# Two-layer conditioned encoder with four token mixers and gated feed-forward

A Trainium2 kernel in Tile, and a series of changes to it. Each change is traced through the code, then its result is given.

Each of two layers runs `mixers` (a gated convolution, a gated spatial MLP, latent attention and a short convolution), `out_proj`, `ffn_up` and a second `out_proj`, while the generator `mods` is stepped by `pump()` to compute modulation columns from `w_mod`. Weights arrive by DMA in four rotating `raw` tiles; those of the large products are split into `F32R` parts `hi` and `lo`, so that these products are sums of three matmuls into six `acc` banks. Smaller results go through two `ms` banks and are copied out by the Scalar and Vector engines; the Pool engine does memsets and powers. Tile derives the semaphores from tile accesses, and slots of one tag are handed out in code order. A few manual dependencies in `to_hT` add an order between the modulation columns and the transposes.

## The inputs

The reference program's inputs, by name, type and shape:

~~~text
x: float32 [1, 256, 2048]
c: float32 [1, 2048]
w_mod: float32 [2, 2048, 12288]
b_mod: float32 [2, 12288]
w_in: float32 [2, 2048, 4288]
gmlp_ln_g: float32 [2, 512]
gmlp_ln_b: float32 [2, 512]
gmlp_w_s: float32 [2, 4, 128, 128]
gmlp_b_s: float32 [2, 4, 128]
mla_q_norm: float32 [2, 384]
mla_w_uq: float32 [2, 384, 768]
mla_kv_norm: float32 [2, 256]
mla_w_ukv: float32 [2, 256, 1024]
sconv_w: float32 [2, 3, 512]
conf_w_dw: float32 [2, 31, 512]
conf_b_dw: float32 [2, 512]
conf_ln_g: float32 [2, 512]
conf_ln_b: float32 [2, 512]
w_out: float32 [2, 2048, 2048]
post_mix_g: float32 [2, 2048]
post_mix_b: float32 [2, 2048]
ffn_w_up: float32 [2, 2048, 11264]
ffn_w_conv: float32 [2, 3, 5632]
ffn_b_conv: float32 [2, 5632]
ffn_w_down: float32 [2, 5632, 2048]
post_ffn_g: float32 [2, 2048]
post_ffn_b: float32 [2, 2048]
~~~

## The kernel

This version passes the check below.

~~~python
from contextlib import ExitStack
import concourse.bass as bass
import concourse.tile as tile
from concourse import mybir
from concourse._compat import with_exitstack
F32 = mybir.dt.float32
F32R = mybir.dt.float32r
AF = mybir.ActivationFunctionType
ALU = mybir.AluOpType
AX = mybir.AxisListType
P = 128
D = 2048
S = 256
DEPTH = 2
W_G = 512
KT = D // P
D_FF = 5632
NF = D_FF // P
Q_LORA = 384
KV_LORA = 256
HEADS = 4
IN_COLS = 4288
C_UV, C_Q, C_SB, C_SC, C_AG = 0, 1024, 1728, 2240, 3264
ALPHA = (2.0 * DEPTH) ** 0.25
LN_EPS = 1e-5
RMS_EPS = 1e-6
ATT_SCALE = 192.0 ** -0.5
NEG = -1e30
SHIFT_M, SCALE_M, GATE_M, SHIFT_F, SCALE_F, GATE_F = range(6)
@with_exitstack
def encoder_kernel(ctx: ExitStack, tc: tile.TileContext, A: dict, consts: bass.AP, out: bass.AP):
    nc = tc.nc
    pe, act, dve, pool = nc.tensor, nc.scalar, nc.vector, nc.gpsimd
    keep = ctx.enter_context(tc.tile_pool(name="keep", bufs=1))
    rawp = ctx.enter_context(tc.tile_pool(name="rawp", bufs=4))
    splitp = ctx.enter_context(tc.tile_pool(name="splitp", bufs=2))
    tmpp = ctx.enter_context(tc.tile_pool(name="tmpp", bufs=4))
    smallp = ctx.enter_context(tc.tile_pool(name="smallp", bufs=2))
    accp = ctx.enter_context(tc.tile_pool(name="accp", bufs=6, space=bass.MemoryType.PSUM))
    msp = ctx.enter_context(tc.tile_pool(name="msp", bufs=2, space=bass.MemoryType.PSUM))
    def raw_tile(name):
        return rawp.tile([P, 2048], F32, tag="raw", name=name)
    def tmp_tile(name):
        return tmpp.tile([P, 512], F32, tag="tmp", name=name)
    def ms_tile(name):
        return msp.tile([P, 512], F32, tag="ms", name=name)
    def acc_tile(name):
        return accp.tile([P, 512], F32, tag="acc", name=name)
    def mm(o, lhsT, rhs, start, stop):
        pe.matmul(o, lhsT, rhs, start=start, stop=stop, skip_group_check=True)
    def ident_act(o, i, scale, bias):
        return act.activation(out=o, in_=i, func=AF.Identity, scale=scale, bias=bias)
    cst = keep.tile([P, 1024], F32, name="cst")
    nc.sync.dma_start(out=cst, in_=consts)
    ident = cst[:, 0:128]
    rot = cst[:, 128:256]
    idup = cst[0:64, 256:384]
    rotdup = cst[0:64, 384:512]
    cosT = cst[:, 512:768]
    sinT = cst[:, 768:1024]
    ones = keep.tile([P, P], F32, name="ones")
    pool.memset(ones, 1.0)
    mhalf = keep.tile([P, 4], F32, name="mhalf")
    pool.memset(mhalf, -0.5)
    def power(o, i):
        pool.tensor_tensor(out=o, in0=i, in1=mhalf[:, : i.shape[1]], op=ALU.pow)
    negm = keep.tile([1, 256], F32, name="negm")
    pool.memset(negm, 0.0)
    pool.memset(negm[:, 192:256], NEG)
    indm = keep.tile([1, 128], F32, name="indm")
    pool.memset(indm, 0.0)
    pool.memset(indm[:, 0:64], 1.0)
    X = []
    for t in range(2):
        x_t = keep.tile([P, D], F32, name=f"x{t}")
        X.append(x_t)
    crow = tmp_tile("crow")
    nc.sync.dma_start(out=crow[0:16, 0:128], in_=A["c"].rearrange("o (k p) -> (o k) p", p=P))
    act.activation(out=crow[0:16, 128:256], in_=crow[0:16, 0:128], func=AF.Silu)
    pst = ms_tile("pst_c")
    pe.transpose(pst[:, 0:16], crow[0:16, 128:256], ident[0:16, 0:16])
    cact = keep.tile([P, 16], F32, name="cact")
    dve.tensor_copy(cact, pst[:, 0:16])
    def load_rows(parts, n, dst):
        r = tmp_tile("rows")
        at = 0
        for ap in parts:
            nc.sync.dma_start(out=r[at : at + ap.shape[0], 0:128], in_=ap)
            at += ap.shape[0]
        assert at == n
        ps = ms_tile("ps_rows")
        pe.transpose(ps[:, 0:n], r[0:n, 0:128], ident[0:n, 0:n])
        dve.tensor_copy(dst, ps[:, 0:n])
    def rows(ap):
        if len(ap.shape) == 1:
            return ap.rearrange("(j p) -> j p", p=P)
        return ap.rearrange("k (j p) -> (k j) p", p=P)
    bcol = []
    for l in range(DEPTH):
        b = keep.tile([P, 96], F32, name=f"bcol{l}")
        bcol.append(b)
    load_rows([rows(A["b_mod"][0])], 96, bcol[0])
    for t in range(2):
        nc.sync.dma_start(out=X[t], in_=A["x"][0, t * P : (t + 1) * P, :])
    PM = []
    PF = []
    for l in range(DEPTH):
        pm = keep.tile([P, 153], F32, name=f"pm{l}")
        pf = keep.tile([P, 176], F32, name=f"pf{l}")
        PM.append(pm)
        PF.append(pf)
    def load_params(l):
        if l > 0:
            load_rows([rows(A["b_mod"][l])], 96, bcol[l])
        load_rows([rows(A["conf_w_dw"][l])], 124, PM[l][:, 0:124])
        load_rows(
            [
                rows(A["mla_q_norm"][l]),
                rows(A["mla_kv_norm"][l]),
                rows(A["sconv_w"][l]),
                rows(A["conf_b_dw"][l]),
                rows(A["conf_ln_g"][l]),
                rows(A["conf_ln_b"][l]),
            ],
            29,
            PM[l][:, 124:153],
        )
        wc = rows(A["ffn_w_conv"][l])
        load_rows([wc[0:128]], 128, PF[l][:, 0:128])
        load_rows([wc[128:132], rows(A["ffn_b_conv"][l])], 48, PF[l][:, 128:176])
    MOD, MOD_BY = {}, {}
    data_dep = mybir.DependencyInfo(mybir.DependencyClass.Sync, mybir.DependencyReason.DATA)
    def mod_piece(l, m, c0, width):
        nk = 2048 // width
        acc = tmpp.tile([P, 1024], F32, tag="macc", name="macc", bufs=2)[:, :width]
        first = True
        for u in range(KT // nk):
            raw = raw_tile("wmod")
            r3 = raw.rearrange("p (k c) -> p k c", k=nk)
            nc.sync.dma_start(
                out=r3,
                in_=A["w_mod"][l, u * nk * P : (u + 1) * nk * P, m * D + c0 : m * D + c0 + width].rearrange(
                    "(k p) c -> p k c", p=P
                ),
            )
            for k in range(nk):
                col = cact[:, u * nk + k : u * nk + k + 1]
                if first:
                    dve.tensor_scalar(out=acc, in0=r3[:, k, :], scalar1=col, scalar2=None, op0=ALU.mult)
                    first = False
                else:
                    dve.scalar_tensor_tensor(
                        out=acc, in0=r3[:, k, :], scalar=col, in1=acc, op0=ALU.mult, op1=ALU.add
                    )
            if u < KT // nk - 1:
                yield
        n = width // P
        ps = ms_tile("ps_mod")
        for j in range(n):
            mm(ps[:, j : j + 1], acc[:, j * P : (j + 1) * P], ones[:, 0:1], True, True)
        k0 = c0 // P
        cols = keep.tile([P, n], F32, name=f"mod_{l}_{m}_{c0}")
        done = dve.scalar_tensor_tensor(
            out=cols,
            in0=ps[:, 0:n],
            scalar=0.0 if m in (SHIFT_M, SHIFT_F) else 1.0,
            in1=bcol[l][:, m * KT + k0 : m * KT + k0 + n],
            op0=ALU.add,
            op1=ALU.add,
        )
        for j in range(n):
            MOD[(l, m, k0 + j)] = cols[:, j : j + 1]
            MOD_BY[(l, m, k0 + j)] = done.ins.name
        yield
    def mod_stream(order):
        for l, m in order:
            for c0 in (0, 1024):
                yield from mod_piece(l, m, c0, 1024)
    mods = mod_stream(
        [(0, GATE_M), (0, SHIFT_F), (0, SCALE_F), (0, GATE_F), (1, SHIFT_M), (1, SCALE_M)]
        + [(1, GATE_M), (1, SHIFT_F), (1, SCALE_F), (1, GATE_F)]
    )
    pace = {"rate": 0.0, "credit": 0.0}
    def pump():
        pace["credit"] += pace["rate"]
        while pace["credit"] >= 1.0:
            pace["credit"] -= 1.0
            if next(mods, "end") == "end":
                pace["rate"] = 0.0
                pace["credit"] = 0.0
    def need(l, m):
        while (l, m, KT - 1) not in MOD:
            next(mods)
    def weights(w, k0, nk, c0, width):
        raw = raw_tile("wraw")
        n = nk * width
        nc.sync.dma_start(
            out=raw[:, :n].rearrange("p (k c) -> p k c", k=nk),
            in_=w[k0 * P : (k0 + nk) * P, c0 : c0 + width].rearrange("(k p) c -> p k c", p=P),
        )
        hi = splitp.tile([P, 2048], F32R, tag="whi", name="whi")
        lo = splitp.tile([P, 2048], F32R, tag="wlo", name="wlo")
        act.copy(hi[:, :n], raw[:, :n])
        dve.tensor_tensor(out=lo[:, :n], in0=raw[:, :n], in1=hi[:, :n].bitcast(F32), op=ALU.subtract)
        return hi, lo
    hT_hi = keep.tile([P, KT, S], F32R, name="hT_hi")
    hT_lo = keep.tile([P, KT, S], F32R, name="hT_lo")
    def cm_tile(ps, half, hi, lo, off, kt, first_in_bank, start, stop):
        o = ps[:, half * S : (half + 1) * S]
        wh = hi[:, off : off + P]
        mm(o, wh, hT_hi[:, kt, :], start and first_in_bank, False)
        mm(o, wh, hT_lo[:, kt, :], False, False)
        mm(o, lo[:, off : off + P], hT_hi[:, kt, :], False, stop)
    def in_group(w, c0, width, name, ntm=0, nk=2, between=None):
        ncm = (width - 512 * ntm) // P
        cps = [acc_tile(f"{name}_c{i}") for i in range((ncm + 1) // 2)]
        tps = [[acc_tile(f"{name}_t{t}{i}") for i in range(ntm)] for t in range(2)]
        for u in range(KT // nk):
            if between is not None:
                between(u)
            hi, lo = weights(w, u * nk, nk, c0, width)
            for k in range(nk):
                kt = u * nk + k
                st, sp = kt == 0, kt == KT - 1
                for i in range(ncm):
                    cm_tile(cps[i // 2], i % 2, hi, lo, k * width + i * P, kt, i % 2 == 0, st, sp)
                for i in range(ntm):
                    off = k * width + ncm * P + i * 512
                    for t in range(2):
                        xh = hT_hi[:, kt, t * P : (t + 1) * P]
                        xl = hT_lo[:, kt, t * P : (t + 1) * P]
                        mm(tps[t][i], xh, hi[:, off : off + 512], st, False)
                        mm(tps[t][i], xh, lo[:, off : off + 512], False, False)
                        mm(tps[t][i], xl, hi[:, off : off + 512], False, sp)
            pump()
        return cps, tps
    def rstd_of(stats, name, want_nmr):
        mv = smallp.tile([P, 2], F32, tag="mv", name=f"mv_{name}", bufs=4)
        dve.bn_aggr(out=mv, in_=stats)
        r = smallp.tile([P, 2], F32, tag="rs", name=f"rs_{name}", bufs=4)
        dve.tensor_scalar(out=r[:, 0:1], in0=mv[:, 1:2], scalar1=LN_EPS, scalar2=None, op0=ALU.add)
        power(r[:, 0:1], r[:, 0:1])
        if want_nmr:
            dve.scalar_tensor_tensor(
                out=r[:, 1:2], in0=mv[:, 0:1], scalar=-1.0, in1=r[:, 0:1], op0=ALU.mult, op1=ALU.mult
            )
        return mv, r
    def new_stats(name):
        return smallp.tile([P, 4, 6], F32, tag="stats", name=f"st_{name}", bufs=4)
    def to_hT(t, q, r, l, m_shift, m_scale):
        xn = tmp_tile("xn")
        i = ident_act(xn, X[t][:, q * 512 : (q + 1) * 512], r[:, 0:1], r[:, 1:2])
        for m in (m_shift, m_scale):
            for name in {MOD_BY[(l, m, q * 4 + j)] for j in range(4)}:
                tc.add_manual_dep(i.ins, name, data_dep, reason="PSUM is free for the modulation first")
        ps = ms_tile("ps_xT")
        for j in range(4):
            pe.transpose(ps[:, j * P : (j + 1) * P], xn[:, j * P : (j + 1) * P], ident)
        hf = tmp_tile("hf")
        for j in range(4):
            kt = q * 4 + j
            ident_act(
                hf[:, j * P : (j + 1) * P],
                ps[:, j * P : (j + 1) * P],
                MOD[(l, m_scale, kt)],
                MOD[(l, m_shift, kt)],
            )
        h3 = hf.rearrange("p (j t) -> p j t", j=4)
        dh = hT_hi[:, q * 4 : q * 4 + 4, t * P : (t + 1) * P]
        dl = hT_lo[:, q * 4 : q * 4 + 4, t * P : (t + 1) * P]
        act.copy(dh, h3)
        dve.tensor_tensor(out=dl, in0=h3, in1=dh.bitcast(F32), op=ALU.subtract)
    def gate_tile(l, m):
        g = keep.tile([P, D], F32, tag="gate", name=f"gate_{l}_{m}")
        for q in range(4):
            dg = tmp_tile("dg")
            for j in range(4):
                dve.tensor_scalar(
                    out=dg[:, j * P : (j + 1) * P],
                    in0=ident,
                    scalar1=MOD[(l, m, q * 4 + j)],
                    scalar2=None,
                    op0=ALU.mult,
                )
            ps = ms_tile("ps_gate")
            mm(ps, ones, dg, True, True)
            act.copy(g[:, q * 512 : (q + 1) * 512], ps)
        return g
    def out_proj(l, w, src, order, gate_of, name, post_g, post_b, then):
        nkt = len(order)
        units = nkt // 2
        skew = 2
        stats = [new_stats(f"{name}{t}") for t in range(2)]
        gate = gb = None
        for nh in range(2):
            ps = [[acc_tile(f"{name}_{nh}{t}{i}") for i in range(2)] for t in range(2)]
            tail = []
            def products(t, item):
                hi, lo, ahi, alo, u = item
                for k in range(2):
                    st = u == 0 and k == 0
                    sp = u == units - 1 and k == 1
                    xh = ahi[:, k * S + t * P : k * S + (t + 1) * P]
                    xl = alo[:, k * S + t * P : k * S + (t + 1) * P]
                    for i in range(2):
                        mm(ps[t][i], xh, hi[:, k * 1024 + i * 512 : k * 1024 + (i + 1) * 512], st, False)
                    for i in range(2):
                        mm(ps[t][i], xh, lo[:, k * 1024 + i * 512 : k * 1024 + (i + 1) * 512], False, False)
                    for i in range(2):
                        mm(ps[t][i], xl, hi[:, k * 1024 + i * 512 : k * 1024 + (i + 1) * 512], False, sp)
            def finish(t):
                for i in range(2):
                    q = nh * 2 + i
                    cols = slice(q * 512, (q + 1) * 512)
                    y = tmp_tile("yg")
                    dve.tensor_tensor(out=y, in0=ps[t][i], in1=gate[:, cols], op=ALU.mult)
                    dve.scalar_tensor_tensor(
                        out=X[t][:, cols], in0=X[t][:, cols], scalar=ALPHA, in1=y, op0=ALU.mult, op1=ALU.add
                    )
                    dve.bn_stats(out=stats[t][:, q, :], in_=X[t][:, cols])
            for u in range(units):
                kt = order[2 * u]
                assert order[2 * u + 1] == kt + 1
                hi, lo = weights(w, kt, 2, nh * 1024, 1024)
                s2 = src[:, kt : kt + 2, :]
                ahi = tmpp.tile([P, 512], F32R, tag="ahi", name="ahi", bufs=2)
                alo = tmpp.tile([P, 512], F32R, tag="alo", name="alo", bufs=2)
                a3 = ahi.rearrange("p (k t) -> p k t", k=2)
                act.copy(a3, s2)
                dve.tensor_tensor(
                    out=alo.rearrange("p (k t) -> p k t", k=2), in0=s2, in1=a3.bitcast(F32), op=ALU.subtract
                )
                item = (hi, lo, ahi, alo, u)
                if nh == 1 and u >= units - skew:
                    tail.append(item)
                else:
                    for t in range(2):
                        products(t, item)
                    pump()
            if nh == 0:
                gate = gate_of()
                for t in range(2):
                    finish(t)
                gb = []
                for src_row in (post_g, post_b):
                    r = raw_tile("gb")
                    nc.sync.dma_start(out=r, in_=src_row.partition_broadcast(P))
                    gb.append(r)
            else:
                for t in range(2):
                    for item in tail:
                        products(t, item)
                for t in range(2):
                    finish(t)
                    mv, r = rstd_of(stats[t], f"{name}p{t}", False)
                    st2 = new_stats(f"{name}q{t}")
                    for q in range(4):
                        cols = slice(q * 512, (q + 1) * 512)
                        xs = X[t][:, cols]
                        dve.scalar_tensor_tensor(
                            out=xs, in0=xs, scalar=mv[:, 0:1], in1=gb[0][:, cols], op0=ALU.subtract, op1=ALU.mult
                        )
                        dve.scalar_tensor_tensor(
                            out=xs, in0=xs, scalar=r[:, 0:1], in1=gb[1][:, cols], op0=ALU.mult, op1=ALU.add
                        )
                        if then is None:
                            nc.sync.dma_start(out=out[0, t * P : (t + 1) * P, cols], in_=xs)
                        else:
                            dve.bn_stats(out=st2[:, q, :], in_=xs)
                    if then is not None:
                        _, r2 = rstd_of(st2, f"{name}r{t}", True)
                        then(t, r2)
    def mixers(l, mixp, y, w_in, between):
        pm = PM[l]
        CW = lambda k, j: pm[:, k * 4 + j : k * 4 + j + 1]
        QG = lambda j: pm[:, 124 + j : 125 + j]
        KVG = lambda j: pm[:, 127 + j : 128 + j]
        SW = lambda k, j: pm[:, 129 + k * 4 + j : 130 + k * 4 + j]
        CB = lambda j: pm[:, 141 + j : 142 + j]
        CG = lambda j: pm[:, 145 + j : 146 + j]
        CLB = lambda j: pm[:, 149 + j : 150 + j]
        def slot(name):
            return mixp.tile([P, 1152], F32, tag="slot", name=name)
        cps, _ = in_group(w_in, C_AG, 1024, f"D{l}", between=between)
        pad = slot("padD")[:, :1144].rearrange("p (j s) -> p j s", j=4)
        pool.memset(pad[:, :, 0:30], 0.0)
        for b in range(2):
            sg = tmp_tile("sg")
            act.activation(out=sg, in_=cps[2 + b], func=AF.Sigmoid)
            dve.tensor_tensor(
                out=pad[:, 2 * b : 2 * b + 2, 30:286],
                in0=cps[b].rearrange("p (j s) -> p j s", j=2),
                in1=sg.rearrange("p (j s) -> p j s", j=2),
                op=ALU.mult,
            )
        yd = y[:, 12:16, :]
        for j in range(4):
            ident_act(yd[:, j, :], pad[:, j, 30:286], CW(30, j), CB(j))
            for k in range(30):
                dve.scalar_tensor_tensor(
                    out=yd[:, j, :],
                    in0=pad[:, j, k : k + 256],
                    scalar=CW(k, j),
                    in1=yd[:, j, :],
                    op0=ALU.mult,
                    op1=ALU.add,
                )
        ps = ms_tile("ps_mean")
        for j in range(4):
            mm(ps[:, :S], ones, yd[:, j, :], j == 0, j == 3)
        for j in range(4):
            dve.scalar_tensor_tensor(
                out=yd[:, j, :], in0=ps[:, :S], scalar=-1.0 / W_G, in1=yd[:, j, :], op0=ALU.mult, op1=ALU.add
            )
        sq = [tmp_tile("sqD0"), tmp_tile("sqD1")]
        for b in range(2):
            act.activation(
                out=sq[b].rearrange("p (j s) -> p j s", j=2), in_=yd[:, 2 * b : 2 * b + 2, :], func=AF.Square
            )
        ps = ms_tile("ps_var")
        for t in range(2):
            for j in range(4):
                o = (j % 2) * S + t * P
                mm(ps[:, t : t + 1], sq[j // 2][:, o : o + P], ones[:, 0:1], j == 0, j == 3)
        rd = smallp.tile([P, 4], F32, tag="rd", name="rd")
        dve.tensor_scalar(
            out=rd[:, 0:2], in0=ps[:, 0:2], scalar1=1.0 / W_G, scalar2=LN_EPS, op0=ALU.mult, op1=ALU.add
        )
        power(rd[:, 2:4], rd[:, 0:2])
        dg = tmp_tile("dgD")
        for t in range(2):
            dve.tensor_scalar(
                out=dg[:, t * P : (t + 1) * P], in0=ident, scalar1=rd[:, 2 + t : 3 + t], scalar2=None, op0=ALU.mult
            )
        ps = ms_tile("ps_rD")
        mm(ps[:, :S], ones, dg[:, :S], True, True)
        for j in range(4):
            dve.tensor_tensor(out=yd[:, j, :], in0=yd[:, j, :], in1=ps[:, :S], op=ALU.mult)
        for j in range(4):
            act.activation(out=yd[:, j, :], in_=yd[:, j, :], func=AF.Silu, scale=CG(j), bias=CLB(j))
        cps, tps = in_group(w_in, C_UV, 1024, f"A{l}", ntm=1)
        ga = raw_tile("gmlp")
        nc.sync.dma_start(
            out=ga[:, 0:512].rearrange("p (h j) -> p h j", h=4), in_=A["gmlp_w_s"][l].rearrange("h i j -> i h j")
        )
        nc.sync.dma_start(out=ga[:, 512:1024], in_=A["gmlp_ln_g"][l].partition_broadcast(P))
        nc.sync.dma_start(out=ga[:, 1024:1536], in_=A["gmlp_ln_b"][l].partition_broadcast(P))
        nc.sync.dma_start(
            out=ga[0:1, 1536:2048], in_=A["gmlp_b_s"][l : l + 1].rearrange("o h i -> o (h i)")
        )
        ua = y[:, 0:4, :]
        for b in range(2):
            act.activation(
                out=ua[:, 2 * b : 2 * b + 2, :],
                in_=cps[b].rearrange("p (j s) -> p j s", j=2),
                func=AF.Gelu_apprx_tanh,
            )
        va = slot("va")[:, :1024].rearrange("p (t c) -> p t c", t=2)
        for t in range(2):
            act.activation(out=va[:, t, :], in_=tps[t][0], func=AF.Gelu_apprx_tanh)
        wT = slot("wT")[:, :512].rearrange("p (h i) -> p h i", h=4)
        ps = ms_tile("ps_wT")
        for h in range(4):
            pe.transpose(ps[:, h * P : (h + 1) * P], ga[:, h * P : (h + 1) * P], ident)
        dve.tensor_copy(wT, ps.rearrange("p (h i) -> p h i", h=4))
        pool.memset(wT[64:128, :, 0:64], 0.0)
        for t in range(2):
            st = smallp.tile([P, 1, 6], F32, tag="stA", name="stA")
            dve.bn_stats(out=st[:, 0, :], in_=va[:, t, :])
            mv, r = rstd_of(st, f"A{t}", False)
            dve.scalar_tensor_tensor(
                out=va[:, t, :], in0=va[:, t, :], scalar=mv[:, 0:1], in1=ga[:, 512:1024], op0=ALU.subtract, op1=ALU.mult
            )
            dve.scalar_tensor_tensor(
                out=va[:, t, :], in0=va[:, t, :], scalar=r[:, 0:1], in1=ga[:, 1024:1536], op0=ALU.mult, op1=ALU.add
            )
        for b in range(2):
            ps = ms_tile("ps_mix")
            for hh in range(2):
                h = 2 * b + hh
                for t in range(2):
                    o = ps[:, hh * S + t * P : hh * S + (t + 1) * P]
                    mm(o, va[:, t, h * P : (h + 1) * P], wT[:, h, :], True, False)
                    mm(o, ones[0:1, :], ga[0:1, 1536 + h * P : 1536 + (h + 1) * P], False, True)
            dve.tensor_tensor(
                out=ua[:, 2 * b : 2 * b + 2, :],
                in0=ua[:, 2 * b : 2 * b + 2, :],
                in1=ps.rearrange("p (j s) -> p j s", j=2),
                op=ALU.mult,
            )
        cps, _ = in_group(w_in, C_Q, 768, f"B{l}")
        wq0, wq1, wkv = raw_tile("wq0"), raw_tile("wq1"), raw_tile("wkv")
        WQ = [wq0[:, 0:768], wq0[:, 768:1536], wq1[:, 0:768]]
        for j in range(3):
            wq = A["mla_w_uq"][l, j * P : (j + 1) * P, :].rearrange("p (h c) -> p h c", h=4)
            nc.sync.dma_start(out=WQ[j][:, 0:512].rearrange("p (h c) -> p h c", h=4), in_=wq[:, :, 0:128])
            nc.sync.dma_start(out=WQ[j][:, 512:768].rearrange("p (h c) -> p h c", h=4), in_=wq[:, :, 128:192])
        nc.sync.dma_start(
            out=wkv.rearrange("p (k c) -> p k c", k=2), in_=A["mla_w_ukv"][l].rearrange("(k p) c -> p k c", p=P)
        )
        qg = slot("qg")[:, :768].rearrange("p (j s) -> p j s", j=3)
        kvr = slot("kvr")[:, :768].rearrange("p (j s) -> p j s", j=3)
        bank = [(cps[i // 2], (i % 2) * S) for i in range(6)]
        sq = [tmp_tile("sqB0"), tmp_tile("sqB1"), tmp_tile("sqB2")]
        sqs = []
        for i in range(5):
            ps, o = bank[i]
            s = sq[i // 2][:, (i % 2) * S : (i % 2) * S + S]
            act.activation(out=s, in_=ps[:, o : o + S], func=AF.Square)
            sqs.append(s)
        for j in range(3):
            ps, o = bank[j]
            act.activation(out=qg[:, j, :], in_=ps[:, o : o + S], func=AF.Copy, scale=QG(j))
        for j in range(2):
            ps, o = bank[3 + j]
            dve.tensor_scalar(out=kvr[:, j, :], in0=ps[:, o : o + S], scalar1=KVG(j), scalar2=None, op0=ALU.mult)
        ps, o = bank[5]
        kc, ks = tmp_tile("kc"), None
        dve.tensor_tensor(out=kc[0:64, 0:S], in0=ps[0:64, o : o + S], in1=cosT[0:64, :], op=ALU.mult)
        dve.tensor_tensor(out=kc[0:64, S : 2 * S], in0=ps[0:64, o : o + S], in1=sinT[0:64, :], op=ALU.mult)
        ps = ms_tile("ps_ss")
        for t in range(2):
            for j in range(3):
                mm(ps[:, t : t + 1], sqs[j][:, t * P : (t + 1) * P], ones[:, 0:1], j == 0, j == 2)
            for j in range(2):
                mm(ps[:, 2 + t : 3 + t], sqs[3 + j][:, t * P : (t + 1) * P], ones[:, 0:1], j == 0, j == 1)
        rr = smallp.tile([P, 8], F32, tag="rr", name="rr")
        dve.tensor_scalar(
            out=rr[:, 0:2], in0=ps[:, 0:2], scalar1=1.0 / Q_LORA, scalar2=RMS_EPS, op0=ALU.mult, op1=ALU.add
        )
        dve.tensor_scalar(
            out=rr[:, 2:4], in0=ps[:, 2:4], scalar1=1.0 / KV_LORA, scalar2=RMS_EPS, op0=ALU.mult, op1=ALU.add
        )
        power(rr[:, 4:8], rr[:, 0:4])
        dve.tensor_scalar(out=rr[:, 4:6], in0=rr[:, 4:6], scalar1=ATT_SCALE, scalar2=None, op0=ALU.mult)
        dg = tmp_tile("dgB")
        for t in range(2):
            dve.tensor_scalar(
                out=dg[:, t * P : (t + 1) * P], in0=ident, scalar1=rr[:, 6 + t : 7 + t], scalar2=None, op0=ALU.mult
            )
        ps = ms_tile("ps_rkv")
        mm(ps[:, :S], ones, dg[:, :S], True, True)
        for j in range(2):
            dve.tensor_tensor(out=kvr[:, j, :], in0=kvr[:, j, :], in1=ps[:, :S], op=ALU.mult)
        rope = slot("rope")[:, :1024].rearrange("p (j s) -> p j s", j=4)
        ps = ms_tile("ps_kr")
        mm(ps[:, :S], idup, kc[0:64, 0:S], True, False)
        mm(ps[:, :S], rotdup, kc[0:64, S : 2 * S], False, True)
        pool.memset(rope[64:128, 2, :], 0.0)
        pool.memset(rope[0:64, 3, :], 0.0)
        act.copy(rope[0:64, 2, :], ps[0:64, :S])
        act.copy(rope[64:128, 3, :], ps[64:128, :S])
        qn = slot("qn")[:, :1024].rearrange("p (j s) -> p j s", j=4)
        for b in range(2):
            ps = ms_tile("ps_qn")
            for hh in range(2):
                h = 2 * b + hh
                for j in range(3):
                    mm(ps[:, hh * S : (hh + 1) * S], WQ[j][:, h * P : (h + 1) * P], qg[:, j, :], j == 0, j == 2)
            act.copy(qn[:, 2 * b : 2 * b + 2, :], ps.rearrange("p (j s) -> p j s", j=2))
        for b in range(2):
            ps = ms_tile("ps_qr")
            for j in range(3):
                mm(ps[:, :S], WQ[j][:, 512 + b * P : 512 + (b + 1) * P], qg[:, j, :], j == 0, j == 2)
            qc = tmp_tile("qc")
            dve.tensor_tensor(out=qc[:, 0:S], in0=ps[:, :S], in1=cosT, op=ALU.mult)
            dve.tensor_tensor(out=qc[:, S : 2 * S], in0=ps[:, :S], in1=sinT, op=ALU.mult)
            ps = ms_tile("ps_qr2")
            mm(ps[:, :S], ident, qc[:, 0:S], True, False)
            mm(ps[:, :S], rot, qc[:, S : 2 * S], False, True)
            act.copy(rope[:, b, :], ps[:, :S])
        kn = slot("kn")[:, :1024].rearrange("p (j s) -> p j s", j=4)
        for b in range(2):
            ps = ms_tile("ps_kn")
            for hh in range(2):
                h = 2 * b + hh
                for j in range(2):
                    mm(
                        ps[:, hh * S : (hh + 1) * S],
                        wkv[:, j * 1024 + h * S : j * 1024 + h * S + P],
                        kvr[:, j, :],
                        j == 0,
                        j == 1,
                    )
            act.copy(kn[:, 2 * b : 2 * b + 2, :], ps.rearrange("p (j s) -> p j s", j=2))
        vv = slot("vv")[:, :1024].rearrange("p (t c) -> p t c", t=2)
        for t in range(2):
            ps = ms_tile("ps_v")
            for j in range(2):
                rv = wkv[:, j * 1024 : (j + 1) * 1024].rearrange("p (h c) -> p h c", h=4)[:, :, 128:256]
                mm(ps, kvr[:, j, t * P : (t + 1) * P], rv, j == 0, j == 1)
            act.copy(vv[:, t, :], ps)
        pT0 = slot("pT0")[:, :1024].rearrange("p (h s) -> p h s", h=4)
        pT1 = slot("pT1")[:, :512].rearrange("p (h s) -> p h s", h=4)
        for blk in range(2):
            nkey = P * (blk + 1)
            per = 512 // nkey
            mask = negm[:, 256 - nkey : 256]
            for g in range(4 // per):
                ps = ms_tile("ps_sc")
                for i in range(per):
                    h = g * per + i
                    o = ps[:, i * nkey : (i + 1) * nkey]
                    qs = slice(blk * P, (blk + 1) * P)
                    mm(o, qn[:, h, qs], kn[:, h, :nkey], True, False)
                    mm(o, rope[:, h // 2, qs], rope[:, 2 + h % 2, :nkey], False, False)
                    mm(o, indm, mask, False, True)
                sm = smallp.tile([P, 16], F32, tag="sm", name="sm", bufs=3)
                p3 = ps.rearrange("p (i k) -> p i k", i=per)
                dve.tensor_reduce(out=sm[:, 0:per], in_=p3, axis=AX.X, op=ALU.max)
                dve.tensor_scalar(
                    out=sm[:, 4 : 4 + per],
                    in0=sm[:, 0:per],
                    scalar1=rr[:, 4 + blk : 5 + blk],
                    scalar2=-1.0,
                    op0=ALU.mult,
                    op1=ALU.mult,
                )
                pt = tmp_tile("p")
                for i in range(per):
                    act.activation(
                        out=pt[:, i * nkey : (i + 1) * nkey],
                        in_=ps[:, i * nkey : (i + 1) * nkey],
                        func=AF.Exp,
                        scale=rr[:, 4 + blk : 5 + blk],
                        bias=sm[:, 4 + i : 5 + i],
                        accum_out=sm[:, 8 + i : 9 + i],
                    )
                dve.reciprocal(out=sm[:, 12 : 12 + per], in_=sm[:, 8 : 8 + per])
                for i in range(per):
                    dve.tensor_scalar(
                        out=pt[:, i * nkey : (i + 1) * nkey],
                        in0=pt[:, i * nkey : (i + 1) * nkey],
                        scalar1=sm[:, 12 + i : 13 + i],
                        scalar2=None,
                        op0=ALU.mult,
                    )
                ps = ms_tile("ps_pT")
                for i in range(4):
                    pe.transpose(ps[:, i * P : (i + 1) * P], pt[:, i * P : (i + 1) * P], ident)
                if blk == 0:
                    dve.tensor_copy(pT0[:, :, 0:P], ps.rearrange("p (h s) -> p h s", h=4))
                else:
                    p4 = ps.rearrange("p (h k s) -> p h k s", h=2, k=2)
                    dve.tensor_copy(pT0[:, 2 * g : 2 * g + 2, P : 2 * P], p4[:, :, 0, :])
                    dve.tensor_copy(pT1[:, 2 * g : 2 * g + 2, :], p4[:, :, 1, :])
        for b in range(2):
            ps = ms_tile("ps_o")
            for hh in range(2):
                h = 2 * b + hh
                o = ps[:, hh * S : (hh + 1) * S]
                mm(o, vv[:, 0, h * P : (h + 1) * P], pT0[:, h, :], True, False)
                mm(o[:, P : 2 * P], vv[:, 1, h * P : (h + 1) * P], pT1[:, h, :], False, True)
            act.copy(y[:, 4 + 2 * b : 6 + 2 * b, :], ps.rearrange("p (j s) -> p j s", j=2))
        cps, _ = in_group(w_in, C_SC, 1024, f"C{l}")
        pad = slot("padC")[:, :1032].rearrange("p (j s) -> p j s", j=4)
        pool.memset(pad[:, :, 0:2], 0.0)
        yc = y[:, 8:12, :]
        for b in range(2):
            sc = tmp_tile("sc")
            act.copy(sc, cps[b])
            dve.tensor_tensor(
                out=pad[:, 2 * b : 2 * b + 2, 2:258],
                in0=cps[2 + b].rearrange("p (j s) -> p j s", j=2),
                in1=sc.rearrange("p (j s) -> p j s", j=2),
                op=ALU.mult,
            )
        for j in range(4):
            act.activation(out=yc[:, j, :], in_=pad[:, j, 2:258], func=AF.Copy, scale=SW(2, j))
            for k in range(2):
                dve.scalar_tensor_tensor(
                    out=yc[:, j, :],
                    in0=pad[:, j, k : k + 256],
                    scalar=SW(k, j),
                    in1=yc[:, j, :],
                    op0=ALU.mult,
                    op1=ALU.add,
                )
        cps, _ = in_group(w_in, C_SB, 512, f"E{l}", nk=4)
        for b in range(2):
            dve.tensor_tensor(
                out=yc[:, 2 * b : 2 * b + 2, :],
                in0=yc[:, 2 * b : 2 * b + 2, :],
                in1=cps[b].rearrange("p (j s) -> p j s", j=2),
                op=ALU.mult,
            )
    def ffn_up(l, ffnp, g):
        pf = PF[l]
        w = A["ffn_w_up"][l]
        col = lambda k, j: pf[:, k * NF + j : k * NF + j + 1]
        widths = [1024] * 5 + [512]
        c0 = 0
        for gi, width in enumerate(widths):
            nk = 2048 // width
            cps, _ = in_group(w, c0, width, f"g{l}{gi}", nk=nk)
            j0 = c0 // P
            for i in range(width // P):
                j = j0 + i
                ps = cps[i // 2][:, (i % 2) * S : (i % 2) * S + S]
                u = tmp_tile("u")[:, :S]
                ident_act(u, ps, col(2, j), col(3, j))
                for k, sh in ((1, 1), (0, 2)):
                    dve.scalar_tensor_tensor(
                        out=u[:, sh:],
                        in0=ps[:, : S - sh],
                        scalar=col(k, j),
                        in1=u[:, sh:],
                        op0=ALU.mult,
                        op1=ALU.add,
                    )
                act.activation(out=g[:, j, :], in_=u, func=AF.Silu)
            cps, _ = in_group(w, D_FF + c0, width, f"v{l}{gi}", nk=nk)
            for b in range(width // 256):
                gs = g[:, j0 + 2 * b : j0 + 2 * b + 2, :]
                dve.tensor_tensor(out=gs, in0=gs, in1=cps[b].rearrange("p (j s) -> p j s", j=2), op=ALU.mult)
            c0 += width
    st0 = [new_stats(f"in{t}") for t in range(2)]
    r0 = []
    for t in range(2):
        for q in range(4):
            dve.bn_stats(out=st0[t][:, q, :], in_=X[t][:, q * 512 : (q + 1) * 512])
        _, r = rstd_of(st0[t], f"in{t}", True)
        r0.append(r)
    def first_between(u):
        if u % 2 == 0:
            q = u // 2
            for m in (SHIFT_M, SCALE_M):
                for _ in mod_piece(0, m, q * 512, 512):
                    pass
            for t in range(2):
                to_hT(t, q, r0[t], 0, SHIFT_M, SCALE_M)
            if u == 0:
                load_params(0)
    for l in range(DEPTH):
        with tc.tile_pool(name=f"mix{l}", bufs=6) as mixp:
            y = mixp.tile([P, KT, S], F32, name=f"y{l}", bufs=1)
            pace["rate"] = 1.2 if l == 0 else 0.62
            mixers(l, mixp, y, A["w_in"][l], first_between if l == 0 else None)
            def gate_m():
                need(l, GATE_M)
                return gate_tile(l, GATE_M)
            def then_f(t, r):
                need(l, SHIFT_F)
                need(l, SCALE_F)
                for q in range(4):
                    to_hT(t, q, r, l, SHIFT_F, SCALE_F)
            order = list(range(12, 16)) + list(range(0, 12))
            out_proj(
                l, A["w_out"][l], y, order, gate_m, f"o{l}", A["post_mix_g"][l], A["post_mix_b"][l], then_f
            )
        with tc.tile_pool(name=f"ffn{l}", bufs=1) as ffnp:
            g = ffnp.tile([P, NF, S], F32, name=f"g{l}")
            pace["rate"] = 0.62
            if l + 1 < DEPTH:
                load_params(l + 1)
            ffn_up(l, ffnp, g)
            def gate_f():
                need(l, GATE_F)
                return gate_tile(l, GATE_F)
            def then_m(t, r):
                need(l + 1, SHIFT_M)
                need(l + 1, SCALE_M)
                for q in range(4):
                    to_hT(t, q, r, l + 1, SHIFT_M, SCALE_M)
            out_proj(
                l,
                A["ffn_w_down"][l],
                g,
                list(range(NF)),
                gate_f,
                f"d{l}",
                A["post_ffn_g"][l],
                A["post_ffn_b"][l],
                then_m if l + 1 < DEPTH else None,
            )
_INS = [
    "x", "c", "w_mod", "b_mod", "w_in", "gmlp_ln_g", "gmlp_ln_b", "gmlp_w_s", "gmlp_b_s",
    "mla_q_norm", "mla_w_uq", "mla_kv_norm", "mla_w_ukv", "sconv_w", "conf_w_dw", "conf_b_dw",
    "conf_ln_g", "conf_ln_b", "w_out", "post_mix_g", "post_mix_b", "ffn_w_up", "ffn_w_conv",
    "ffn_b_conv", "ffn_w_down", "post_ffn_g", "post_ffn_b",
]
def _constants():
    import numpy as np
    eye = np.eye(128, dtype=np.float32)
    rot64 = np.zeros((64, 64), np.float32)
    for r in range(32):
        rot64[r + 32, r] = -1.0
        rot64[r, r + 32] = 1.0
    rot = np.zeros((128, 128), np.float32)
    rot[:64, :64] = rot64
    rot[64:, 64:] = rot64
    c = np.zeros((128, 1024), np.float32)
    c[:, 0:128] = eye
    c[:, 128:256] = rot
    c[0:64, 256:320] = eye[:64, :64]
    c[0:64, 320:384] = eye[:64, :64]
    c[0:64, 384:448] = rot64
    c[0:64, 448:512] = rot64
    inv = (10000.0 ** (-np.arange(0, 64, 2, dtype=np.float64) / 64.0)).astype(np.float32)
    ang = (np.arange(256, dtype=np.float32)[None, :] * inv[:, None]).astype(np.float32)
    c[:, 512:768] = np.tile(np.cos(ang.astype(np.float64)), (4, 1)).astype(np.float32)
    c[:, 768:1024] = np.tile(np.sin(ang.astype(np.float64)), (4, 1)).astype(np.float32)
    return c
def build(inputs):
    import numpy as np
    import concourse.bacc as bacc
    nc = bacc.Bacc("TRN2", target_bir_lowering=False, num_devices=1)
    arrays, A = {}, {}
    for name in _INS:
        a = np.ascontiguousarray(inputs[name])
        arrays[f"in_{name}_dram"] = a
        A[name] = nc.dram_tensor(f"in_{name}_dram", a.shape, mybir.dt.from_np(a.dtype), kind="ExternalInput").ap()
    c = _constants()
    arrays["in_consts_dram"] = c
    consts = nc.dram_tensor("in_consts_dram", c.shape, F32, kind="ExternalInput").ap()
    out = nc.dram_tensor("out_0_dram", (1, S, D), F32, kind="ExternalOutput").ap()
    with tile.TileContext(nc) as tc:
        encoder_kernel(tc, A, consts, out)
    return nc, arrays
def kernel(**inputs):
    from concourse.bass_utils import run_bass_kernel_spmd
    nc, arrays = build(inputs)
    r = run_bass_kernel_spmd(nc, [arrays], core_ids=[0])
    return r.results[0]["out_0_dram"]
~~~

## The check

Each version is built for the chip and then run in the instruction-level simulator with its race detector on. The run must end, and the outputs must be finite and agree with the reference within bounds. A version can fail by a data race (a PSUM bank conflict among them), a semaphore race, a deadlock, NaN or inf, wrong values, a read of memory that it has not written, or a refusal by the build. The simulator fills memory that was never written with NaN and refuses most reads of bytes that still belong to an earlier tile. Tile gives a tile its slot at its first write; tiles of one tag take their slots in the order in which the code first writes them, while other ready work may be reordered; a deadlock over slots is found when the kernel is built.

## Change 1, to the kernel above

~~~diff
--- before.py
+++ after.py
@@ -498,6 +498,7 @@
         nc.sync.dma_start(
             out=wkv.rearrange("p (k c) -> p k c", k=2), in_=A["mla_w_ukv"][l].rearrange("(k p) c -> p k c", p=P)
         )
+        WQ = [wq0[:, 0:768], wq0[:, 768:1536], wq1[:, 0:768]]
         qg = slot("qg")[:, :768].rearrange("p (j s) -> p j s", j=3)
         kvr = slot("kvr")[:, :768].rearrange("p (j s) -> p j s", j=3)
         bank = [(cps[i // 2], (i % 2) * S) for i in range(6)]
@@ -556,7 +557,7 @@
             for hh in range(2):
                 h = 2 * b + hh
                 for j in range(3):
-                    mm(ps[:, hh * S : (hh + 1) * S], WQ[j][:, h * P : (h + 1) * P], qg[:, j, :], j == 0, j == 2)
+                    mm(ps[:, hh * S : (hh + 1) * S], WQ[j][:, h * 192 : h * 192 + P], qg[:, j, :], j == 0, j == 2)
             act.copy(qn[:, 2 * b : 2 * b + 2, :], ps.rearrange("p (j s) -> p j s", j=2))
         for b in range(2):
             ps = ms_tile("ps_qr")
~~~

The change repeats the `WQ` assignment after the weight loads and makes the `qn` matmuls take head `h` from columns `h * 192` to `h * 192 + P` of `WQ[j]`. Two things are to be checked: whether those columns hold head `h`'s 128 non-rotary weights as the DMAs place them, and whether the `ps_qr` slice from `512 + b * P` holds the rotary weights of heads `2b` and `2b + 1`.

For each `j` the first DMA writes `WQ[j][:, 0:512]`, viewed as 4 heads of 128 columns, from `wq[:, :, 0:128]`. Head `h`'s non-rotary weights therefore lie in columns `h * 128` to `h * 128 + 128`. The second DMA puts four rotary groups of 64 into columns 512 to 768. The repeated `WQ` assignment forms the same three views and moves no data. A stride of 192 belongs to the DRAM order, not to this one. Head 0 reads 0:128, which is its own. Head 1 reads 192:320, the second half of head 1 and the first half of head 2. Head 2 reads 384:512, which is head 3. Head 3 reads 576:704, the rotary weights of heads 1 and 2.

The `ps_qr` slice starts at `512 + b * P`, which is `512 + 2b * 64`, and spans two groups of 64: heads `2b` and `2b + 1`. That place holds.

All 768 columns are written and the accesses stay ordered, so nothing stops the run. `qn` for heads 1 to 3 comes wholly or partly from foreign weights, their scores against `kn` are wrong, and so are `y[:, 5:8, :]` and the output.

Verdict: it gives wrong values.

Result: the version gave wrong values.

~~~text
output 0 (1, 256, 2048): relative error 1.028e+00 (under 2e-2 is asked for); farthest at (0, 158, 589): -1.8534437417984009 for 6.744287967681885
~~~

## Change 2, to the kernel above

~~~diff
--- before.py
+++ after.py
@@ -32,7 +32,7 @@
     nc = tc.nc
     pe, act, dve, pool = nc.tensor, nc.scalar, nc.vector, nc.gpsimd
     keep = ctx.enter_context(tc.tile_pool(name="keep", bufs=1))
-    rawp = ctx.enter_context(tc.tile_pool(name="rawp", bufs=4))
+    rawp = ctx.enter_context(tc.tile_pool(name="rawp", bufs=5))
     splitp = ctx.enter_context(tc.tile_pool(name="splitp", bufs=2))
     tmpp = ctx.enter_context(tc.tile_pool(name="tmpp", bufs=4))
     smallp = ctx.enter_context(tc.tile_pool(name="smallp", bufs=2))
@@ -49,7 +49,7 @@
     def mm(o, lhsT, rhs, start, stop):
         pe.matmul(o, lhsT, rhs, start=start, stop=stop, skip_group_check=True)
     def ident_act(o, i, scale, bias):
-        return act.activation(out=o, in_=i, func=AF.Identity, scale=scale, bias=bias)
+        act.activation(out=o, in_=i, func=AF.Identity, scale=scale, bias=bias)
     cst = keep.tile([P, 1024], F32, name="cst")
     nc.sync.dma_start(out=cst, in_=consts)
     ident = cst[:, 0:128]
@@ -128,11 +128,10 @@
         wc = rows(A["ffn_w_conv"][l])
         load_rows([wc[0:128]], 128, PF[l][:, 0:128])
         load_rows([wc[128:132], rows(A["ffn_b_conv"][l])], 48, PF[l][:, 128:176])
-    MOD, MOD_BY = {}, {}
-    data_dep = mybir.DependencyInfo(mybir.DependencyClass.Sync, mybir.DependencyReason.DATA)
+    MOD = {}
     def mod_piece(l, m, c0, width):
         nk = 2048 // width
-        acc = tmpp.tile([P, 1024], F32, tag="macc", name="macc", bufs=2)[:, :width]
+        acc = tmpp.tile([P, 1024], F32, tag="macc", name="macc", bufs=1)[:, :width]
         first = True
         for u in range(KT // nk):
             raw = raw_tile("wmod")
@@ -160,7 +159,7 @@
             mm(ps[:, j : j + 1], acc[:, j * P : (j + 1) * P], ones[:, 0:1], True, True)
         k0 = c0 // P
         cols = keep.tile([P, n], F32, name=f"mod_{l}_{m}_{c0}")
-        done = dve.scalar_tensor_tensor(
+        dve.scalar_tensor_tensor(
             out=cols,
             in0=ps[:, 0:n],
             scalar=0.0 if m in (SHIFT_M, SHIFT_F) else 1.0,
@@ -170,7 +169,6 @@
         )
         for j in range(n):
             MOD[(l, m, k0 + j)] = cols[:, j : j + 1]
-            MOD_BY[(l, m, k0 + j)] = done.ins.name
         yield
     def mod_stream(order):
         for l, m in order:
@@ -249,10 +247,7 @@
         return smallp.tile([P, 4, 6], F32, tag="stats", name=f"st_{name}", bufs=4)
     def to_hT(t, q, r, l, m_shift, m_scale):
         xn = tmp_tile("xn")
-        i = ident_act(xn, X[t][:, q * 512 : (q + 1) * 512], r[:, 0:1], r[:, 1:2])
-        for m in (m_shift, m_scale):
-            for name in {MOD_BY[(l, m, q * 4 + j)] for j in range(4)}:
-                tc.add_manual_dep(i.ins, name, data_dep, reason="PSUM is free for the modulation first")
+        ident_act(xn, X[t][:, q * 512 : (q + 1) * 512], r[:, 0:1], r[:, 1:2])
         ps = ms_tile("ps_xT")
         for j in range(4):
             pe.transpose(ps[:, j * P : (j + 1) * P], xn[:, j * P : (j + 1) * P], ident)
~~~

The change gives `rawp` five buffers and `macc` one, and removes the manual dependencies from `to_hT` on the modulation columns. Two things are to be checked: whether each `mod_piece` can obtain and release the single `macc` slot when `first_between` runs between steps of `mods`, and whether `ps_mod` and `ps_xT` tiles still obtain `msp` slots in a workable order.

With `pace["rate"]` at 1.2, the `pump()` calls after `u` = 0 and `u` = 1 of group `D0` each step `mods` once. The first `GATE_M` piece has 8 units and yields after each of the first seven. After two steps its `acc` holds the only `macc` slot, with six units to come. At `u` = 2 `first_between` runs `mod_piece(0, SHIFT_M, 512, 512)`, whose first `dve.tensor_scalar` needs that slot.

The four `wmod` loads of that piece need no `macc` and fill four `raw` slots. The first `wmod` of the `SCALE_M` piece takes the fifth, and its second finds none. The third `wmod` of `GATE_M` stands in the code behind all eight of these and the `wraw` of `u` = 2, and one tag is served in code order. So `GATE_M` waits for `raw`, `raw` waits for the `SHIFT_M` Vector instructions, those wait for `macc`, and `macc` waits for `GATE_M`. The circle is closed when the kernel is built.

In `msp` both `ps_mod` tiles of a `q` precede its `ps_xT` in the code, and the `MOD` columns still carry the data dependency. That order is workable.

Verdict: it deadlocks.

Result: the version deadlocked.

~~~text
DeadlockException: Deadlock detected!
Tile macc_377 (needed by I-380, InstTensorScalarPtr from kernel.py::148) is waiting for a slot of tag 'macc' (without tag= or offset=, a tile's tag is its name) of pool 'tmpp' (bufs=1); all of that tag's slots are held by macc_314.
Tile wmod_416 (needed by I-417, InstDMACopy from kernel.py::139) is waiting for a slot of tag 'raw' of pool 'rawp' (bufs=5); all of that tag's slots are held by wmod_378, wmod_384, wmod_390, wmod_396, wmod_410.
If the tiles on a line above must be live at the same time, raise bufs= for their tag or give some of them another tag.
  line 817, in kernel: nc, arrays = build(inputs)
  line 812, in build: with tile.TileContext(nc) as tc:
~~~

## Change 3, to the kernel above

~~~diff
--- before.py
+++ after.py
@@ -49,7 +49,7 @@
     def mm(o, lhsT, rhs, start, stop):
         pe.matmul(o, lhsT, rhs, start=start, stop=stop, skip_group_check=True)
     def ident_act(o, i, scale, bias):
-        return act.activation(out=o, in_=i, func=AF.Identity, scale=scale, bias=bias)
+        act.activation(out=o, in_=i, func=AF.Identity, scale=scale, bias=bias)
     cst = keep.tile([P, 1024], F32, name="cst")
     nc.sync.dma_start(out=cst, in_=consts)
     ident = cst[:, 0:128]
@@ -128,8 +128,7 @@
         wc = rows(A["ffn_w_conv"][l])
         load_rows([wc[0:128]], 128, PF[l][:, 0:128])
         load_rows([wc[128:132], rows(A["ffn_b_conv"][l])], 48, PF[l][:, 128:176])
-    MOD, MOD_BY = {}, {}
-    data_dep = mybir.DependencyInfo(mybir.DependencyClass.Sync, mybir.DependencyReason.DATA)
+    MOD = {}
     def mod_piece(l, m, c0, width):
         nk = 2048 // width
         acc = tmpp.tile([P, 1024], F32, tag="macc", name="macc", bufs=2)[:, :width]
@@ -160,7 +159,7 @@
             mm(ps[:, j : j + 1], acc[:, j * P : (j + 1) * P], ones[:, 0:1], True, True)
         k0 = c0 // P
         cols = keep.tile([P, n], F32, name=f"mod_{l}_{m}_{c0}")
-        done = dve.scalar_tensor_tensor(
+        dve.scalar_tensor_tensor(
             out=cols,
             in0=ps[:, 0:n],
             scalar=0.0 if m in (SHIFT_M, SHIFT_F) else 1.0,
@@ -170,7 +169,6 @@
         )
         for j in range(n):
             MOD[(l, m, k0 + j)] = cols[:, j : j + 1]
-            MOD_BY[(l, m, k0 + j)] = done.ins.name
         yield
     def mod_stream(order):
         for l, m in order:
@@ -249,10 +247,7 @@
         return smallp.tile([P, 4, 6], F32, tag="stats", name=f"st_{name}", bufs=4)
     def to_hT(t, q, r, l, m_shift, m_scale):
         xn = tmp_tile("xn")
-        i = ident_act(xn, X[t][:, q * 512 : (q + 1) * 512], r[:, 0:1], r[:, 1:2])
-        for m in (m_shift, m_scale):
-            for name in {MOD_BY[(l, m, q * 4 + j)] for j in range(4)}:
-                tc.add_manual_dep(i.ins, name, data_dep, reason="PSUM is free for the modulation first")
+        ident_act(xn, X[t][:, q * 512 : (q + 1) * 512], r[:, 0:1], r[:, 1:2])
         ps = ms_tile("ps_xT")
         for j in range(4):
             pe.transpose(ps[:, j * P : (j + 1) * P], xn[:, j * P : (j + 1) * P], ident)
@@ -323,8 +318,8 @@
                 assert order[2 * u + 1] == kt + 1
                 hi, lo = weights(w, kt, 2, nh * 1024, 1024)
                 s2 = src[:, kt : kt + 2, :]
-                ahi = tmpp.tile([P, 512], F32R, tag="ahi", name="ahi", bufs=2)
-                alo = tmpp.tile([P, 512], F32R, tag="alo", name="alo", bufs=2)
+                ahi = tmpp.tile([P, 512], F32R, tag="ahi", name="ahi", bufs=3)
+                alo = tmpp.tile([P, 512], F32R, tag="alo", name="alo", bufs=3)
                 a3 = ahi.rearrange("p (k t) -> p k t", k=2)
                 act.copy(a3, s2)
                 dve.tensor_tensor(
@@ -697,7 +692,7 @@
             for i in range(width // P):
                 j = j0 + i
                 ps = cps[i // 2][:, (i % 2) * S : (i % 2) * S + S]
-                u = tmp_tile("u")[:, :S]
+                u = ffnp.tile([P, S], F32, tag="u", name="u", bufs=2)
                 ident_act(u, ps, col(2, j), col(3, j))
                 for k, sh in ((1, 1), (0, 2)):
                     dve.scalar_tensor_tensor(
~~~

The change removes the manual dependencies from `to_hT`, gives `ahi` and `alo` three buffers each, and allocates `u` from `ffnp` with two buffers. Two things are to be checked: whether `ps_mod` and `ps_xT` tiles still share the two `msp` slots without a circular wait, and whether all pools open together still fit in SBUF with the added buffers.

In code order each `ms` tile is finished before the next is requested: `ps_mod` ends at the `dve.scalar_tensor_tensor` into `cols` with no `yield` between, `ps_xT` at the four `ident_act` calls into `hf`. One of two slots suffices. Those calls read `MOD` columns whose `ps_mod` stands earlier, because `first_between` completes its pieces and `then_f` and `then_m` call `need` before `to_hT`. Slots of the tag go out in code order, so no `ps_xT` overtakes the `ps_mod` it needs, and the data dependency through `cols` remains. Likewise one `u` of two is live, `tail` keeps two `ahi` and `alo` of three, and `macc` holds the suspended piece and the current one.

Per partition `keep` takes 66.3 KiB (`X` 16, `hT_hi` and `hT_lo` 32, `gate` 8, `cst` 4, the rest 6.3), `rawp` 32, `splitp` 32, `tmpp` 8 + 8 + 6 + 6 = 28 and `smallp` 1: 159.3. The Trainium skill, "SBUF — State Buffer", gives about 208 usable, leaving 48.7. `mixp` needs 6 × 4.5 + 16 = 43; `ffnp`, opened after it closes, 44 + 2 = 46. Both fit.

Verdict: it passes the check.

Result: the version passed the check.
